# A change to a kernel

A Trainium2 kernel in raw Bass. Each change is traced through the code before it is run; then its result is given, and at the end why.

## The inputs

From the reference program:

~~~python
D_MODEL = 1024
BATCH = 1
SEQ = 128
DEPTH = 4
DEC_BATCH = 1
DEC_SEQ = 1024
PAST_LEN = 128
GRID_W = 64
N_MIXERS = 3
D_INNER = D_MODEL
RMS_EPS = 1e-6
RWKV_HEAD = 64
RWKV_HEADS = D_INNER // RWKV_HEAD
DECAY_LORA = 64
ICL_LORA = 64
GN_EPS = 64e-5
HEAD_DIM = 64
N_HEADS = D_INNER // HEAD_DIM
KV_HEADS = 4
Q_PER_KV = N_HEADS // KV_HEADS
ROPE_FREQS = HEAD_DIM // 4
ROPE_BASE = 10000.0
Q_BLOCK = 128
ATTN_IN_COLS = (N_HEADS + 2 * KV_HEADS) * HEAD_DIM + D_INNER
CONV_W = 3
N_LAYERS_A = (DEPTH + 2) // 3
N_LAYERS_B = (DEPTH + 1) // 3
N_LAYERS_C = DEPTH // 3
kernel_name = 'hybrid_rwkv7_gqa_shortconv_diffusion_step'
~~~

The reference program's inputs, by name, type and shape:

~~~text
x_prompt: float32 [1, 128, 1024]
x_sample: float32 [1, 1024, 1024]
state_rwkv: float32 [1, 2, 2, 16, 64, 64]
cache_k: float32 [1, 1, 128, 4, 64]
cache_v: float32 [1, 1, 128, 4, 64]
c: float32 [1, 1024]
c_ctx: float32 [1024]
norm_pre: float32 [4, 1024]
norm_post: float32 [4, 1024]
w_ada: float32 [4, 1024, 3072]
b_ada: float32 [4, 3072]
rwkv_mu: float32 [2, 6, 1024]
rwkv_w_in: float32 [2, 4, 1024, 1024]
rwkv_decay0: float32 [2, 2, 1024]
rwkv_decay1: float32 [2, 2, 1024, 64]
rwkv_decay2: float32 [2, 2, 64, 1024]
rwkv_icl0: float32 [2, 2, 1024]
rwkv_icl1: float32 [2, 2, 1024, 64]
rwkv_icl2: float32 [2, 2, 64, 1024]
rwkv_k_k: float32 [2, 1024]
rwkv_k_a: float32 [2, 1024]
rwkv_r_k: float32 [2, 16, 64]
rwkv_gn_w: float32 [2, 1024]
rwkv_gn_b: float32 [2, 1024]
rwkv_w_out: float32 [2, 1024, 1024]
attn_w_in: float32 [1, 1024, 2560]
attn_q_norm: float32 [1, 64]
attn_k_norm: float32 [1, 64]
attn_w_out: float32 [1, 1024, 1024]
conv_w_in: float32 [1, 1024, 4096]
conv_w: float32 [1, 3, 1024]
conv_b: float32 [1, 1024]
conv_w_out: float32 [1, 1024, 1024]
~~~

## The kernel

This version passes the check below. Parts that the changes do not touch are left out, as marked.

~~~python
from contextlib import ExitStack
import math
import numpy as np
import concourse.bass as bass
from concourse import mybir
from concourse.alu_op_type import AluOpType as ALU
ACT = mybir.ActivationFunctionType
F32 = mybir.dt.float32
P = 128
D = 1024
NB = D // P
CTX = 128
LAT = 1024
T = CTX + LAT
# ... lines 15 to 18 left out
HD = 64
# ... lines 20 to 22 left out
LEVELS = 7
# ... lines 24 to 26 left out
R_SW, R_A, R_R, R_K, R_KK, R_V = range(6)
class Core:
    pass
def build(nc, io, layers=(0, 1, 2, 3)):
# ... lines 31 to 37 left out
    with ctx:
# ... lines 39 to 44 left out
        g.ident = sb("ident", [P, P])
# ... lines 46 to 51 left out
        g.ps = ctx.enter_context(nc.psum_tensor("ps", [P, 8, 512], F32))
# ... lines 53 to 74 left out
    at = 0
# ... lines 76 to 83 left out
    at = chan_layout()[name] + i
# ... lines 85 to 102 left out
def phase_start(nc, g):
    io = g.io
    c = chan_layout()
    with ExitStack() as ctx:
        sem = Sems(nc, ctx)
# ... lines 108 to 112 left out
        at = 2 * wsz
        rows = g.arena[0:2, at:at + 3072]
# ... lines 115 to 194 left out
def phase_prenorm(nc, g, layer):
# ... lines 196 to 200 left out
    with ExitStack() as ctx:
        sem = Sems(nc, ctx)
# ... lines 203 to 231 left out
def load_slabs(sp, g, first, count, slab_in, proj_done, n0=0):
    def one(n, s, free=True):
        if free:
            sp.wait_ge(proj_done, n - WSLOTS + 1)
        src = g.io["w"][bass.ds(first - n0 + n, 1)].rearrange("o p k -> (o p) k")
# ... lines 237 to 257 left out
def project(pe, g, rhs, count, n0, slab_in, evacuated, proj_done):
    def one(n, u):
        s = (n0 + u) % WSLOTS
        bank = 3 * ((n0 + u) % 2)
# ... lines 262 to 285 left out
    at = 2 * (W_RWKV + NB)
# ... lines 287 to 290 left out
def phase_rwkv_project(nc, g, layer, j):
# ... lines 292 to 294 left out
    with ExitStack() as ctx:
        sem = Sems(nc, ctx)
# ... lines 297 to 313 left out
        def _(act):
            for m in range(4):
                arr = (A_R, A_K, A_V, A_G)[m]
                for b in range(NB):
# ... lines 318 to 324 left out
                    dst = g.scan_in[b::NB, arr].rearrange("t p n -> p t n")
# ... lines 326 to 354 left out
def phase_rwkv_lora(nc, g, j):
# ... lines 356 to 362 left out
    with ExitStack() as ctx:
        sem = Sems(nc, ctx)
        up_in, up_mm, up_sb, kc_ok, sq_ok, norm_mm, root_ok, clamp_ok, inv_ok, kk_ok = sem(
# ... lines 366 to 411 left out
        def _(act):
            for b in range(NB):
# ... lines 414 to 427 left out
                if b >= 2:
                    act.wait_ge(clamp_ok, b - 1)
                    act.wait_ge(inv_ok, b - 1)
# ... lines 431 to 434 left out
        def _(dve):
# ... lines 436 to 445 left out
            for b in range(NB):
# ... lines 447 to 449 left out
                nc.vector.tensor_scalar(root[b % 2], root[b % 2], 1e-12, None, ALU.max).then_inc(clamp_ok, 1)
                dve.wait_ge(clamp_ok, b + 1)
                if b >= 2:
                    dve.wait_ge(kk_stored[b % 2], 16 * (b // 2))
                nc.vector.reciprocal(inv[b % 2], root[b % 2]).then_inc(inv_ok, 1)
                dve.wait_ge(inv_ok, b + 1)
# ... lines 456 to 462 stand in the diff
    def take(*shape):
        n = int(np.prod(shape))
        ap = g.arena[:, at[0]:at[0] + n]
        at[0] += n
        assert at[0] <= 4 * NB * T
        names = "abcd"[:len(shape)]
        if len(shape) == 1:
            return ap
# ... lines 471 to 477 stand in the diff
    cum, d1, d0, kd, bb, eA, eR, eB = [take(4, P) for _ in range(8)]
# ... lines 479 to 486 stand in the diff
    hout = [stage[:, 1536 + i * 256:1792 + i * 256].rearrange("p (a b) -> p a b", a=4) for i in range(2)]
    def mask(name):
        return masks[:, MASKS[name]].rearrange("p (o d) n -> p o d n", o=1).to_broadcast([P, 2, 2, P])
    def sd(ap):
# ... lines 491 to 499 stand in the diff
    with ExitStack() as ctx:
# ... lines 501 to 509 stand in the diff
        block = ctx.enter_context(nc.Block())
        def each_pair(eng, fn):
            for q in range(6):
                fn(q, q % 2, q // 2)
            with eng.Fori(3, PAIRS // 2 - 1) as i:
                for p in range(2):
                    fn(2 * i + p, p, i)
            for q in range(PAIRS - 2, PAIRS):
                fn(q, q % 2, q // 2)
        known = lambda q: isinstance(q, int)
        @block.sync
        def _(sp):
            sp.dma_start(masks, io["masks"]).then_inc(const_in, 16)
            sp.dma_start(reset, io["reset"]).then_inc(const_in, 16)
            sp.dma_start(g.state[0:NB], io["state_in"][j]).then_inc(init_in, 16)
            def load_raw(q, p, i):
                for s in range(2):
                    n = 2 * q + s
                    back = (NB - 1 - n) if known(q) and q < CTX_PAIRS else ((NT + 1) * NB - 1) - n
                    f = lambda a0, a1, m: g.scan_in[bass.ds(m, 1), a0:a1].rearrange("o a p t -> p (o a) t")
                    sp.dma_start(raw[p][:, 0:6, 2 * s, :], f(A_SW0, A_V + 1, n)).then_inc(raw_in[p], 16)
                    sp.dma_start(raw[p][:, 2:6, 2 * s + 1, :], f(A_R, A_V + 1, back)).then_inc(raw_in[p], 16)
                    sp.dma_start(raw[p][:, 0:2, 2 * s + 1, :], f(A_SW1, A_A1 + 1, back)).then_inc(raw_in[p], 16)
                sp.dma_start(ka[p], io["ka"][j][bass.ds(q, 1)].rearrange("o p n -> (o p) n")).then_inc(raw_in[p], 16)
            load_raw(0, 0, 0)
            def pair(q, p, i):
                if not known(q) or q + 1 < PAIRS:
                    if not known(q) or q >= 1:
                        sp.wait_ge(tok_mm, 3 * q)
# ... lines 539 to 545 stand in the diff
                    sp.wait_ge(init_in, 16)
                    for_slot = 2 * q - NB
                    sp.dma_start(hin[p].rearrange("p (s d) n -> p s d n", s=2),
                                 g.state[bass.ds(for_slot, 2)].rearrange("s p d n -> p s d n")).then_inc(hin_in[p], 16)
# ... lines 550 to 646 stand in the diff
            chain_state(c, p)
            chain_y(c, p)
        @block.scalar
# ... lines 650 to 718 stand in the diff
                flat = lambda a: a.rearrange("p a n -> p (a n)")
                V.tensor_tensor_scan(flat(cum), reset, raw[p][:, R_SW].rearrange("p a n -> p (a n)"), 0.0, op0=ALU.mult, op1=ALU.add).then_inc(scan_ok, 1)
                dve.wait_ge(scan_ok, q + 1)
# ... lines 722 to 813 stand in the diff
            def prep(q, p):
# ... lines 815 to 823 stand in the diff
                    prep(q + 1, 1 - p)
            each_pair(pool, pair)
def phase_rwkv_finish(nc, g, j):
    og = g.big[0]
    load = [g.big[1], g.big[2]]
    YF, YB, RR, KK_, VV, GG, A0, A1 = range(8)
# ... lines 830 to 834 left out
    V, A = nc.vector, nc.scalar
    with ExitStack() as ctx:
        sem = Sems(nc, ctx)
        y_ok, mean_mm, yc_ok, sq_ok, var_mm, root_ok, inv_ok, yn_ok, ya_ok, as_ok, t_ok, kd_ok, p_ok, bonus_mm, bonus_ok, y2_ok, sig_ok, silu_ok, out_ok = sem(
            "y_ok", "mean_mm", "yc_ok", "sq_ok", "var_mm", "root_ok", "inv_ok", "yn_ok", "ya_ok", "as_ok", "t_ok", "kd_ok", "p_ok", "bonus_mm",
            "bonus_ok", "y2_ok", "sig_ok", "silu_ok", "out_ok")
        in_ = [sem(f"block_in{i}") for i in range(2)]
        block = ctx.enter_context(nc.Block())
        @block.sync
        def _(sp):
            for b in range(NB):
                if b >= 2:
                    sp.wait_ge(out_ok, b - 1)
                dst = lambda i: load[b % 2][:, i, :].rearrange("p (t n) -> p t n", n=P)
                sp.dma_start(dst(YF), g.scan_y[b::NB, :, 0].rearrange("t p n -> p t n")).then_inc(in_[b % 2], 16)
                sp.dma_start(dst(YB)[:, 0], g.scan_y[NB - 1 - b, :, 1]).then_inc(in_[b % 2], 16)
                for i in range(1, NT):
                    sp.dma_start(dst(YB)[:, i], g.scan_y[NB * (NT - i) + NB - 1 - b, :, 1]).then_inc(in_[b % 2], 16)
                for i, a in ((RR, A_R), (KK_, A_K), (VV, A_V), (GG, A_G), (A0, A_A0), (A1, A_A1)):
                    sp.dma_start(dst(i), g.scan_in[b::NB, a].rearrange("t p n -> p t n")).then_inc(in_[b % 2], 16)
        @block.tensor
        def _(pe):
            def heads(src, banks, done):
                for c in range(CH):
                    mm = pe.matmul(g.ps[:, banks + c, 0:CW] if banks < 6 else g.ps[:, 6, 0:CW], g.head_ones[:, :],
                                   src[:, c * CW:(c + 1) * CW], start=True, stop=True)
                mm.then_inc(done, 1)
            for b in range(NB):
                pe.wait_ge(y_ok, b + 1)
# ... lines 864 to 873 left out
        def _(act):
            for b in range(NB):
# ... lines 876 to 879 left out
                A.activation(sig, load[b % 2][:, GG, :], ACT.Sigmoid).then_inc(sig_ok, 1)
# ... lines 881 to 883 left out
                A.activation(sq, yy, ACT.Square).then_inc(sq_ok, 1)
                act.wait_ge(var_mm, b + 1)
                if b:
                    act.wait_ge(inv_ok, b)
                A.activation(as3(root), slot_view(g.ps[:, 0:3, :]), ACT.Sqrt, bias=g.eps[:, 0:1], scale=1.0 / HD).then_inc(root_ok, 1)
        @block.vector
        def _(dve):
            for b in range(NB):
# ... lines 892 to 895 left out
                V.tensor_tensor(yy, ld[:, YF, :], ld[:, YB, :], op=ALU.add).then_inc(y_ok, 1)
                dve.wait_ge(as_ok, b + 1)
                V.tensor_scalar(asum[b % 2], asum[b % 2], -2.0, ch(g, "k_a", 8 * j + b), ALU.add, ALU.mult).then_inc(t_ok, 1)
                dve.wait_ge(t_ok, b + 1)
                V.scalar_tensor_tensor(asum[b % 2], asum[b % 2], 2.0, ld[:, KK_, :], op0=ALU.add, op1=ALU.mult).then_inc(kd_ok, 1)
# ... lines 901 to 903 left out
                V.scalar_tensor_tensor(as3(yy), slot_view(g.ps[:, 0:3, :]), -1.0 / HD, as3(yy), op0=ALU.mult, op1=ALU.add).then_inc(yc_ok, 1)
# ... lines 905 to 940 left out
def phase_attention_project(nc, g):
# ... lines 942 to 946 left out
    V, A = nc.vector, nc.scalar
    QK = NB + 2
    with ExitStack() as ctx:
        sem = Sems(nc, ctx)
        v_in, tab_in, ctx_in, v_mm, v_ok, out_st, proj_done, sq_ok, norm_mm, rot_mm, ms_ok, root_ok, inv_ok, c_ok, s_ok, t_ok, q_ok, sig_ok, silu_ok, qw_ok = sem(
# ... lines 952 to 1059 left out
def phase_attention(nc, g):
    q, sg = g.big[1], g.big[2]
    keys, vals, _, _, _ = attn_memory(g)
# ... lines 1063 to 1068 left out
    V, A = nc.vector, nc.scalar
    SCALE = HD ** -0.5
    UNITS = 2 * NT
    rows = [slice(0, HD), slice(HD, P)]
    with ExitStack() as ctx:
        sem = Sems(nc, ctx)
        zero_ok, qz_ok, sc_mm, max_ok, bias_ok, exp_ok, rinv_ok, p_ok, tr_mm, tr_ok, pv_mm, o_ok = sem(
# ... lines 1076 to 1095 left out
        def _(pe):
# ... lines 1097 to 1111 left out
            def values(b, kv, u):
# ... lines 1113 to 1117 left out
                for m, (k0, kn) in enumerate(batches(t)):
                    bk = 6 + (batch_at(u) + m) % 2
# ... lines 1120 to 1150 left out
        def _(act):
            def head(b, u):
# ... lines 1153 to 1157 left out
                src = g.ps[:, 3 * s, 0:P] if t == 0 else slot_view(g.ps[:, 3 * s:3 * s + 3, :])
                dst = prob[s][:, 0:P] if t == 0 else as3(prob[s])
                A.activation(dst, src, ACT.Exp, bias=bias[s], scale=SCALE, accum_out=rsum[s]).then_inc(exp_ok, 1)
            def tail(b, u):
                t, s = u // 2, u % 2
                bt = BATCHES * b + batch_at(u)
                for m, (k0, kn) in enumerate(batches(t)):
                    act.wait_ge(tr_mm, bt + m + 1)
                    bk = 6 + (batch_at(u) + m) % 2
# ... lines 1167 to 1222 left out
def phase_conv(nc, g):
# ... lines 1224 to 1226 left out
    V, A = nc.vector, nc.scalar
    with ExitStack() as ctx:
        sem = Sems(nc, ctx)
        proj_done, evacuated, c_ok, u_ok, w1_ok, w0_ok, w2_ok, b_ok, sig_ok, silu_ok, out_ok = sem(
# ... lines 1231 to 1263 left out
        def _(dve):
            for b in range(NB):
# ... lines 1266 to 1275 left out
                for i, (_, a0, a1) in enumerate(token_ranges()):
                    V.scalar_tensor_tensor(cv[:, a0:a1 - 1], uu[:, a0 + 1:a1], w(2), cv[:, a0:a1 - 1], op0=ALU.mult, op1=ALU.add).then_inc(w2_ok, 1)
                dve.wait_ge(w2_ok, 2 * b + 2)
                V.tensor_copy(g.flag[:, 2:3], g.flag[:, 1:2]).then_inc(u_ok, 1)
# ... lines 1280 to 1285 left out
                dve.wait_ge(u_ok, b + 1)
                V.tensor_tensor(og[:, b, :], cv, gg, op=ALU.mult).then_inc(silu_ok, 1)
                dve.wait_ge(silu_ok, b + 1)
def residual(nc, g, ada, tmp, b, x_ok):
    for c, a0, a1 in token_ranges():
        nc.vector.scalar_tensor_tensor(g.x[:, b, a0:a1], tmp[:, b, a0:a1], ada[:, 16 + b, c:c + 1], g.x[:, b, a0:a1],
                                       op0=ALU.mult, op1=ALU.add).then_inc(x_ok, 1)
def phase_output(nc, g, layer):
# ... lines 1294 to 1302 left out
    V, A = nc.vector, nc.scalar
    with ExitStack() as ctx:
        sem = Sems(nc, ctx)
        proj_done, evacuated, sq_ok, sq_used, ms_ok, root_ok, rstd_ok, tmp_ok, x_ok = sem(
            "proj_done", "evacuated", "sq_ok", "sq_used", "ms_ok", "root_ok", "rstd_ok", "tmp_ok", "x_ok")
        slab_in = [sem(f"slab_in{i}") for i in range(WSLOTS)]
# ... lines 1309 to 1318 left out
        def _(act):
            for b in range(NB):
                act.wait_ge(proj_done, b + 1)
                A.copy(as3(m[:, b, :]), slot_view(g.ps[:, 3 * (b % 2):3 * (b % 2) + 3, :])).then_inc(evacuated, 1)
            act.wait_ge(evacuated, NB)
            for b in range(NB):
                if b >= 2:
                    act.wait_ge(sq_used, b - 1)
                A.activation(sq[b % 2], m[:, b, :], ACT.Square).then_inc(sq_ok, 1)
            act.wait_ge(ms_ok, 1)
            A.activation(root, ms, ACT.Sqrt).then_inc(root_ok, 1)
        @block.vector
        def _(dve):
            dve.wait_ge(sq_used, NB)
            V.tensor_scalar(as3(ms), slot_view(g.ps[:, 0:3, :]), 1.0 / D, RMS_EPS, ALU.mult, ALU.add).then_inc(ms_ok, 1)
# ... lines 1334 to 1352 left out
def constants():
    t = np.arange(P)
    row, col = t[:, None], t[None, :]
    out = {}
    masks = np.zeros((P, len(MASKS), 2, P), np.float32)
    def put(name, fwd, bwd):
        masks[:, MASKS[name], 0] = fwd
        masks[:, MASKS[name], 1] = bwd
    put("strict", row < col, row > col)
    put("incl", row <= col, row >= col)
# ... lines 1363 to 1371 stand in the diff
    reset[:, :, 0] = 0
    out["reset"] = reset.reshape(P, 4 * P)
    out["ident"] = np.eye(P, dtype=np.float32)
    out["ones"] = np.ones((P, P), np.float32)
    out["head_ones"] = (row // HD == col // HD).astype(np.float32)
    f = HD // 4
# ... lines 1378 to 1380 left out
    d = np.arange(P) % HD
# ... lines 1382 to 1392 left out
def columns(v):
    return np.asarray(v).reshape(-1, P).T
# ... lines 1395 to 1397 left out
def layout(i):
# ... lines 1399 to 1401 left out
    io["x"] = x.T.reshape(NB, P, T).transpose(1, 0, 2)
# ... lines 1403 to 1412 left out
    cols = np.concatenate([np.arange(h * HD, (h + 1) * HD) for h in order])
# ... lines 1414 to 1419 left out
    w += [slabs(wi[:, cols]), slabs(wi[:, D:D + 256]), slabs(wi[:, D + 512:][:, cols]), slabs(f["attn_w_out"][0][cols])]
# ... lines 1421 to 1424 left out
    for a, n in enumerate(("rwkv_decay2", "rwkv_icl2")):
# ... lines 1426 to 1431 left out
    st = f["state_rwkv"][0].transpose(0, 1, 2, 4, 3).reshape(2, 2, NB, P, HD)
    io["state_in"] = np.stack([st[:, 0], st[:, 1, ::-1]], 3)
    ka = f["rwkv_k_a"].reshape(2, NB, P)
    both = np.stack([ka, ka[:, ::-1]], -1)
    both = np.tile(both.reshape(2, 4, 2, P, 2), (1, NT, 1, 1, 1))
    io["ka"] = both.transpose(0, 1, 3, 2, 4).reshape(2, PAIRS, P, 4)
    return {k: np.ascontiguousarray(v) for k, v in io.items()}
OUTS = {"y": (P, NB, T), "state_out": (2, NB, P, 2, HD), "k_out": (P, 2, P), "v_out": (P, 256)}
def program(nc, arrays, **kw):
    io = {k: nc.dram_tensor(f"in_{k}", a.shape, F32, kind="ExternalInput").ap() for k, a in arrays.items()}
    io.update({k: nc.dram_tensor(f"out_{k}", s, F32, kind="ExternalOutput").ap() for k, s in OUTS.items()})
# ... lines 1443 to 1447 left out
    both = np.stack([fwd, bwd], 1).reshape(2, 2, 16, HD, HD).transpose(0, 1, 2, 4, 3)
# ... lines 1449 to 1460 left out
~~~

## The check

Each version is built for the chip and then run in the instruction-level simulator with its race detector on. The run must end, and the outputs must be finite and agree with the reference within bounds. A version can fail by a data race, a semaphore race, a deadlock, NaN or inf, wrong values, a read of memory that it has not written, or a refusal by the build. The simulator fills memory that was never written with NaN and refuses most reads of bytes that still belong to an earlier tile.

## Change 1, to the kernel above

~~~diff
--- before.py
+++ after.py
@@ -456,7 +456,7 @@
                 nc.vector.tensor_tensor(inv[b % 2], inv[b % 2], kc[b % 2], op=ALU.mult).then_inc(kk_ok, 1)
 PAIRS = NT * NB // 2
 CTX_PAIRS = NB // 2
-MASKS = {name: i for i, name in enumerate(("strict", "incl", "lv0", "lv0t", "lv1", "lv2", "lv3", "lv4", "lv5", "lv6", "eye"))}
+MASKS = {name: i for i, name in enumerate(("strict", "incl", "lv0t", "lv1", "lv2", "lv3", "lv4", "lv5", "eye"))}
 def phase_scan(nc, g, j):
     io = g.io
     at = [0]
@@ -471,7 +471,8 @@
         return ap.rearrange("p (%s) -> p %s" % (" ".join(names), " ".join(names)), **dict(zip(names, shape)))
     raw = [take(6, 4, P) for _ in range(2)]
     ka = [take(4) for _ in range(2)]
-    wA, wR, wK, wB = [[take(4, P) for _ in range(2)] for _ in range(4)]
+    wA, wR = [[take(4, P) for _ in range(2)] for _ in range(2)]
+    wB, wK = [[[take(4, P) for _h in range(2)] for _ in range(2)] for _ in range(2)]
     inv_t, tak_t, trb_t, trk_t = [[[take(4, P) for _h in range(2)] for _ in range(2)] for _ in range(4)]
     tokB, tokK, tokV = [[take(4, P) for _ in range(2)] for _ in range(3)]
     tab_t, X, XT, U = [[take(4, P) for _h in range(2)] for _ in range(4)]
@@ -479,8 +480,8 @@
     masks = take(len(MASKS), 2, P)
     reset = take(4 * P)
     f_in, f_out = [[take(4) for _ in range(2)] for _ in range(2)]
-    rhs_sb_, sa_sb_ = [[take(4, HD) for _h in range(2)] for _ in range(2)]
-    hs, hn = take(4, HD), take(4, HD)
+    rhs_sb, sa_sb, hs = take(4, P), take(4, P), take(4, P)
+    hn = take(4, HD)
     stage = g.stage[:, :, :].rearrange("p a b -> p (a b)")
     ystage = [stage[:, i * 512:(i + 1) * 512].rearrange("p (a b) -> p a b", a=4) for i in range(2)]
     hin = [stage[:, 1024 + i * 256:1280 + i * 256].rearrange("p (a b) -> p a b", a=4) for i in range(2)]
@@ -491,9 +492,11 @@
         return ap.rearrange("p (s d) n -> p s d n", s=2)
     def bank(i):
         return g.ps[:, i, :].rearrange("p (a n) -> p a n", a=4)
-    b_u, b_x, b_xt, b_ch = [[bank(2 * i), bank(2 * i + 1)] for i in range(4)]
-    ch_rhs = [g.ps[:, 6 + h, 0:256].rearrange("p (a n) -> p a n", a=4) for h in range(2)]
-    ch_sa = [g.ps[:, 6 + h, 256:512].rearrange("p (a n) -> p a n", a=4) for h in range(2)]
+    b_u, b_x, b_xt = [[bank(2 * i), bank(2 * i + 1)] for i in range(3)]
+    b_rhs, b_sa = bank(6), bank(7)
+    bk_rhs, bk_sa = [g.ps[:, 6 + i, :].rearrange("p (t a n) -> p t a n", t=2, a=4) for i in range(2)]
+    bk_rhs, bk_sa = [[bk[:, t] for t in range(2)] for bk in (bk_rhs, bk_sa)]
+    b_st = g.ps[:, 6, 0:256].rearrange("p (a n) -> p a n", a=4)
     rows = [slice(0, HD), slice(HD, P)]
     cols = rows
     V = nc.vector
@@ -501,9 +504,10 @@
         sem = Sems(nc, ctx)
         const_in, init_in, scan_ok, d1_ok, d0_ok, exp_ok, fac_ok, t_ok, kd_ok, b_ok, w_ok, wp_ok = sem(
             "const_in", "init_in", "scan_ok", "d1_ok", "d0_ok", "exp_ok", "fac_ok", "t_ok", "kd_ok", "b_ok", "w_ok", "wp_ok")
-        gram_mm, u_mm, x_mm, late_mm, tok_mm = sem("gram_mm", "u_mm", "x_mm", "late_mm", "tok_mm")
-        tab_ok, x0_ok, eye_ok, u_ok, xa_ok, xt_ok, late_ok, tok_ok = sem(
-            "tab_ok", "x0_ok", "eye_ok", "u_ok", "xa_ok", "xt_ok", "late_ok", "tok_ok")
+        gram_mm, x1_mm, u_mm, x_mm, t_mm, f_mm, late_mm, tok_mm = sem(
+            "gram_mm", "x1_mm", "u_mm", "x_mm", "t_mm", "f_mm", "late_mm", "tok_mm")
+        zero_ok, zero_k_ok, tab_ok, x0_ok, eye_ok, x1_ok, u_ok, xa_ok, xt_ok, u6_ok, inv_ok, late_ok, tok_ok = sem(
+            "zero_ok", "zero_k_ok", "tab_ok", "x0_ok", "eye_ok", "x1_ok", "u_ok", "xa_ok", "xt_ok", "u6_ok", "inv_ok", "late_ok", "tok_ok")
         rhs_mm, sa_mm, st_mm, y_mm, rhs_ok, sa_ok, y_ok, hs_ok, hn_ok, ho_ok = sem(
             "rhs_mm", "sa_mm", "st_mm", "y_mm", "rhs_ok", "sa_ok", "y_ok", "hs_ok", "hn_ok", "ho_ok")
         raw_in, hin_in, y_stored, h_stored = [[sem(f"{n}{i}") for i in range(2)] for n in ("raw_in", "hin_in", "y_stored", "h_stored")]
@@ -539,7 +543,7 @@
                     sp.wait_ge(init_in, 16)
                     load_raw(q + 1, 1 - p, 0)
                 if not known(q) or q >= CTX_PAIRS:
-                    sp.wait_ge(hs_ok, 4 * (q - 1))
+                    sp.wait_ge(hs_ok, 2 * (q - 1))
                     sp.wait_ge(init_in, 16)
                     if not known(q) or q >= 2 * CTX_PAIRS:
                         sp.wait_ge(h_stored[p], 16 * i - 16)
@@ -550,97 +554,137 @@
             each_pair(sp, pair)
         @block.tensor
         def _(pe):
-            def units():
-                return range(4)
+            U4 = range(4)
             def chain_rhs(c, p):
-                pe.wait_ge(hs_ok, 4 * c + 4)
-                pe.wait_ge(y_ok, 2 * c)
-                for h in range(2):
-                    for u in units():
-                        pe.matmul(ch_rhs[h][:, u, :], wA[p][rows[h], u, :], hs[rows[h], u, :], start=True, stop=False)
-                        mm = pe.matmul(ch_rhs[h][:, u, :], tak_t[p][h][:, u, :], tokV[p][:, u, cols[h]], start=False, stop=True)
-                    mm.then_inc(rhs_mm, 1)
+                pe.wait_ge(hs_ok, 2 * c + 2)
+                pe.wait_ge(hn_ok, 2 * c)
+                pe.wait_ge(tok_ok, 3 * c + 3)
+                for u in U4:
+                    pe.matmul(b_rhs[:, u, :], wA[p][:, u, :], hs[:, u, :], start=True, stop=False)
+                    for z in range(2):
+                        for h in range(2):
+                            mm = pe.matmul(b_rhs[rows[z], u, cols[h]], tak_t[p][h][:, u, cols[z]], tokV[p][:, u, cols[h]],
+                                           start=False, stop=h == 1)
+                mm.then_inc(rhs_mm, 1)
             def chain_sa(c, p):
-                for h in range(2):
-                    pe.wait_ge(rhs_ok, 2 * c + h + 1)
-                    for u in units():
-                        mm = pe.matmul(ch_sa[h][:, u, :], inv_t[p][h][:, u, :], rhs_sb_[h][:, u, :], start=True, stop=True)
-                    mm.then_inc(sa_mm, 1)
+                pe.wait_ge(rhs_ok, c + 1)
+                for u in U4:
+                    for h in range(2):
+                        for z in range(2):
+                            mm = pe.matmul(b_sa[rows[z], u, cols[h]], inv_t[p][h][:, u, cols[z]], rhs_sb[:, u, cols[h]],
+                                           start=True, stop=True)
+                mm.then_inc(sa_mm, 1)
             def chain_state(c, p):
-                for h in range(2):
-                    pe.wait_ge(sa_ok, 2 * c + h + 1)
-                    for u in units():
-                        pe.matmul(ch_rhs[h][rows[h], u, :], tokB[p][:, u, cols[h]], sa_sb_[h][:, u, :], start=True, stop=False)
-                        mm = pe.matmul(ch_rhs[h][rows[h], u, :], tokK[p][:, u, cols[h]], tokV[p][:, u, cols[h]], start=False, stop=True)
-                    mm.then_inc(st_mm, 1)
+                pe.wait_ge(sa_ok, c + 1)
+                for u in U4:
+                    for h in range(2):
+                        pe.matmul(b_st[rows[h], u, :], tokB[p][:, u, cols[h]], sa_sb[:, u, cols[h]], start=True, stop=False)
+                        mm = pe.matmul(b_st[rows[h], u, :], tokK[p][:, u, cols[h]], tokV[p][:, u, cols[h]], start=False, stop=True)
+                mm.then_inc(st_mm, 1)
             def chain_y(c, p):
-                for h in range(2):
-                    pe.wait_ge(hn_ok, 2 * c + h + 1)
-                    for u in units():
-                        out = b_ch[h][rows[h], u, :]
-                        pe.matmul(out, sa_sb_[h][:, u, :], trb_t[p][h][:, u, :], start=True, stop=False)
-                        pe.matmul(out, hs[rows[h], u, :], wR[p][rows[h], u, :], start=False, stop=False)
+                for u in U4:
+                    pe.matmul(b_sa[:, u, :], hs[:, u, :], wR[p][:, u, :], start=True, stop=False)
+                    for h in range(2):
+                        out = b_sa[rows[h], u, :]
+                        pe.matmul(out, sa_sb[:, u, cols[h]], trb_t[p][h][:, u, :], start=False, stop=False)
                         mm = pe.matmul(out, tokV[p][:, u, cols[h]], trk_t[p][h][:, u, :], start=False, stop=True)
-                    mm.then_inc(y_mm, 1)
+                mm.then_inc(y_mm, 1)
+            def tok_head(bk, p, h):
+                pe.wait_ge(const_in, 32)
+                for t, src in enumerate((wB, wK)):
+                    for u in U4:
+                        mm = pe.transpose(bk[t][:, u, :], src[p][h][rows[h], u, :], g.ident[rows[h], cols[h]])
+                mm.then_inc(tok_mm, 1)
             def pair(q, p, i):
                 chain = not known(q) or q >= 1
                 c = q - 1
-                pe.wait_ge(w_ok, 2 * q + 2)
-                pe.wait_ge(wp_ok, 2 * q + 2)
+                pe.wait_ge(w_ok, 3 * q + 3)
+                for h in range(2):
+                    if chain:
+                        pe.wait_ge(late_ok, 6 * q - 4 + h)
+                    for u in U4:
+                        mm = pe.matmul(b_u[h][:, u, :], wB[p][h][:, u, :], wA[p][:, u, :], start=True, stop=True)
+                    mm.then_inc(gram_mm, 1)
                 if chain:
-                    pe.wait_ge(tok_ok, 3 * q)
+                    chain_rhs(c, 1 - p)
+                if chain:
                     pe.wait_ge(late_ok, 6 * q)
                 for h in range(2):
-                    for u in units():
-                        mm = pe.matmul(b_u[h][:, u, :], wB[p][rows[h], u, :], wA[p][rows[h], u, :], start=True, stop=True)
-                    mm.then_inc(gram_mm, 1)
-                for h in range(2):
-                    for u in units():
-                        mm = pe.matmul(b_x[h][:, u, :], wA[p][rows[h], u, :], wB[p][rows[h], u, :], start=True, stop=True)
-                    mm.then_inc(gram_mm, 1)
-                for k in range(1, LEVELS):
+                    pe.wait_ge(eye_ok, 2 * q + h + 1)
+                    for u in U4:
+                        mm = pe.transpose(b_x[h][:, u, :], XT[h][:, u, :], g.ident[:, :])
+                    mm.then_inc(x1_mm, 1)
+                if chain:
+                    chain_sa(c, 1 - p)
+                for k in range(1, LEVELS - 1):
                     for h in range(2):
                         if k == 1:
-                            pe.wait_ge(tab_ok, 2 * q + h + 1)
-                            pe.wait_ge(eye_ok, 4 * q + 2 * h + 2)
+                            pe.wait_ge(x1_ok, 2 * q + h + 1)
                         else:
                             pe.wait_ge(xa_ok, 10 * q + 2 * (k - 2) + h + 1)
-                            pe.wait_ge(xt_ok, 12 * q + 2 * (k - 2) + h + 1)
-                        for u in units():
+                        for u in U4:
                             mm = pe.matmul(b_u[h][:, u, :], tab_t[h][:, u, :], X[h][:, u, :], start=True, stop=True)
                         mm.then_inc(u_mm, 1)
-                    if chain:
-                        {1: chain_rhs, 2: chain_sa, 3: chain_state, 4: chain_y}.get(k, lambda c, p: None)(c, 1 - p)
+                        if k > 1:
+                            for u in U4:
+                                mm = pe.transpose(b_xt[h][:, u, :], X[h][:, u, :], g.ident[:, :])
+                            mm.then_inc(t_mm, 1)
+                    if chain and k == 2:
+                        chain_state(c, 1 - p)
+                    if chain and k == 3:
+                        chain_y(c, 1 - p)
+                    if k == 4:
+                        if chain:
+                            pe.wait_ge(hn_ok, 2 * q)
+                        for u in U4:
+                            mm = pe.transpose(b_rhs[:, u, :], raw[p][:, R_V, u, :], g.ident[:, :])
+                        mm.then_inc(tok_mm, 1)
+                    if k == 5:
+                        if chain:
+                            pe.wait_ge(y_ok, q)
+                        pe.wait_ge(wp_ok, 3 * q + 3)
+                        tok_head(bk_sa, p, 0)
                     for h in range(2):
-                        pe.wait_ge(u_ok, 12 * q + 2 * (k - 1) + h + 1)
-                        if k < LEVELS - 1:
-                            for u in units():
-                                pe.matmul(b_x[h][:, u, :], XT[h][:, u, :], U[h][:, u, :], start=True, stop=True)
-                        for u in units():
-                            mm = pe.matmul(b_xt[h][:, u, :], U[h][:, u, :], XT[h][:, u, :], start=True, stop=True)
+                        pe.wait_ge(u_ok, 10 * q + 2 * (k - 1) + h + 1)
+                        if k > 1:
+                            pe.wait_ge(xt_ok, 10 * q + 2 * (k - 2) + h + 1)
+                        for u in U4:
+                            mm = pe.matmul(b_x[h][:, u, :], XT[h][:, u, :], U[h][:, u, :], start=True, stop=True)
                         mm.then_inc(x_mm, 1)
                 for h in range(2):
-                    for u in units():
-                        mm = pe.matmul(b_u[h][:, u, :], wK[p][rows[h], u, :], wA[p][rows[h], u, :], start=True, stop=True)
+                    pe.wait_ge(xa_ok, 10 * q + 8 + h + 1)
+                    for u in U4:
+                        d = u % 2
+                        mm = pe.matmul(b_u[h][rows[1 - d], u, 0:HD], tab_t[h][:, u, cols[1 - d]], X[h][:, u, cols[d]], start=True, stop=True)
+                    mm.then_inc(u_mm, 1)
+                    for u in U4:
+                        mm = pe.transpose(b_xt[h][:, u, :], X[h][:, u, :], g.ident[:, :])
+                    mm.then_inc(t_mm, 1)
+                pe.wait_ge(tok_ok, 3 * q + 1)
+                tok_head(bk_rhs, p, 1)
+                for h in range(2):
+                    pe.wait_ge(u6_ok, 4 * q + 2 * h + 2)
+                    pe.wait_ge(xt_ok, 10 * q + 8 + h + 1)
+                    for u in U4:
+                        d = u % 2
+                        mm = pe.matmul(b_x[h][rows[d], u, 0:HD], U[h][:, u, 0:HD], inv_t[p][h][:, u, cols[1 - d]], start=True, stop=True)
+                    mm.then_inc(f_mm, 1)
+                for h in range(2):
+                    for u in U4:
+                        mm = pe.matmul(b_u[h][:, u, :], wK[p][h][:, u, :], wA[p][:, u, :], start=True, stop=True)
                     mm.then_inc(late_mm, 1)
                 for h in range(2):
-                    for u in units():
-                        mm = pe.matmul(b_x[h][:, u, :], wB[p][rows[h], u, :], wR[p][rows[h], u, :], start=True, stop=True)
+                    for u in U4:
+                        mm = pe.matmul(b_xt[h][:, u, :], wB[p][h][:, u, :], wR[p][:, u, :], start=True, stop=True)
                     mm.then_inc(late_mm, 1)
                 for h in range(2):
-                    pe.wait_ge(xt_ok, 12 * q + 10 + h + 1)
-                    for u in units():
-                        mm = pe.matmul(b_xt[h][:, u, :], wK[p][rows[h], u, :], wR[p][rows[h], u, :], start=True, stop=True)
+                    pe.wait_ge(inv_ok, 4 * q + 2 * h + 2)
+                    for u in U4:
+                        mm = pe.matmul(b_x[h][:, u, :], wK[p][h][:, u, :], wR[p][:, u, :], start=True, stop=True)
                     mm.then_inc(late_mm, 1)
-                for t, (bk, src) in enumerate(((b_u[0], wB[p]), (b_u[1], wK[p]), (b_x[0], raw[p][:, R_V]))):
-                    pe.wait_ge(late_ok, 6 * q + t + 1)
-                    for u in units():
-                        mm = pe.transpose(bk[:, u, :], src[:, u, :], g.ident[:, :])
-                    mm.then_inc(tok_mm, 1)
             pe.wait_ge(const_in, 32)
             each_pair(pe, pair)
             c, p = PAIRS - 1, 1
-            pe.wait_ge(tok_ok, 3 * PAIRS)
             pe.wait_ge(late_ok, 6 * PAIRS)
             chain_rhs(c, p)
             chain_sa(c, p)
@@ -650,69 +694,98 @@
         def _(act):
             A = nc.scalar
             def chain_rhs(c):
-                for h in range(2):
-                    act.wait_ge(rhs_mm, 2 * c + h + 1)
-                    A.copy(rhs_sb_[h], ch_rhs[h]).then_inc(rhs_ok, 1)
+                act.wait_ge(rhs_mm, c + 1)
+                A.copy(rhs_sb, b_rhs).then_inc(rhs_ok, 1)
             def chain_sa(c):
-                for h in range(2):
-                    act.wait_ge(sa_mm, 2 * c + h + 1)
-                    act.wait_ge(y_mm, 2 * c)
-                    A.copy(sa_sb_[h], ch_sa[h]).then_inc(sa_ok, 1)
+                act.wait_ge(sa_mm, c + 1)
+                A.copy(sa_sb, b_sa).then_inc(sa_ok, 1)
             def chain_out(c, p, i, ctx_pair):
-                act.wait_ge(ho_ok, 4 * c + 4)
+                act.wait_ge(ho_ok, c + 1)
                 n = 2 * c
                 dst = (io["state_out"][j] if ctx_pair else g.state)[bass.ds(n, 2)].rearrange("s p d n -> p s d n")
                 act.dma_start(dst, hout[p].rearrange("p (s d) n -> p s d n", s=2)).then_inc(h_stored[p], 16)
-                for h in range(2):
-                    act.wait_ge(y_mm, 2 * c + h + 1)
-                    if h == 0:
-                        act.wait_ge(y_stored[p], 16 * i)
-                    A.copy(ystage[p][rows[h]], b_ch[h][rows[h]]).then_inc(y_ok, 1)
-                act.wait_ge(y_ok, 2 * c + 2)
+            def chain_y(c, p, i):
+                act.wait_ge(y_mm, c + 1)
+                act.wait_ge(y_stored[p], 16 * i)
+                A.copy(ystage[p], b_sa).then_inc(y_ok, 1)
+                act.wait_ge(y_ok, c + 1)
+                n = 2 * c
                 act.dma_start(g.scan_y[bass.ds(n, 2)].rearrange("s p d n -> p s d n"),
                               ystage[p].rearrange("p (s d) n -> p s d n", s=2)).then_inc(y_stored[p], 16)
-            def exps(q):
+            def exps(q, which=range(6)):
                 act.wait_ge(d0_ok, q + 1)
-                act.wait_ge(w_ok, 2 * q)
-                act.wait_ge(wp_ok, 2 * q)
+                act.wait_ge(w_ok, 3 * q)
+                act.wait_ge(wp_ok, 3 * q)
                 s_ = -DECAY_SCALE
-                for d, out, src, sign in ((0, eB, d1, -s_), (1, eB, d0, s_), (0, eA, d0, s_), (1, eA, d1, -s_),
-                                          (0, eR, d1, s_), (1, eR, d0, -s_)):
+                todo = ((0, eB, d1, -s_), (1, eA, d1, -s_), (0, eR, d1, s_), (1, eB, d0, s_), (0, eA, d0, s_), (1, eR, d0, -s_))
+                for e in which:
+                    d, out, src, sign = todo[e]
                     A.activation(sd(out)[:, :, d, :], sd(src)[:, :, d, :], ACT.Exp, scale=sign).then_inc(exp_ok, 1)
             def factors(q, p):
                 s_ = -DECAY_SCALE
                 for d, out, src, col in ((0, f_in[p], cum, HD - 1), (1, f_out[p], cum, HD - 1), (0, f_out[p], d1, P - 1), (1, f_in[p], d1, P - 1)):
                     A.activation(out.rearrange("p (s d) -> p s d", s=2)[:, :, d], sd(src)[:, :, d, col], ACT.Exp, scale=s_).then_inc(fac_ok, 1)
-            def tok(q, p):
-                for t, (bk, dst) in enumerate(((b_u[0], tokB[p]), (b_u[1], tokK[p]), (b_x[0], tokV[p]))):
-                    act.wait_ge(tok_mm, 3 * q + t + 1)
-                    A.copy(dst, bk).then_inc(tok_ok, 1)
+            def tok(q, t, bk, dst):
+                act.wait_ge(tok_mm, 3 * q + t + 1)
+                A.copy(dst, bk).then_inc(tok_ok, 1)
+            def tok_head(q, h, bk, p):
+                act.wait_ge(tok_mm, 3 * q + h + 2)
+                A.copy(tokB[p][:, :, cols[h]], bk[0])
+                A.copy(tokK[p][:, :, cols[h]], bk[1]).then_inc(tok_ok, 1)
             exps(0)
             factors(0, 0)
             def pair(q, p, i):
                 chain = not known(q) or q >= 1
                 c = q - 1
+                nxt = not known(q) or q + 1 < PAIRS
+                ci = i - 1 if p == 0 else i
                 if chain:
                     chain_rhs(c)
+                for h in range(2):
+                    act.wait_ge(x1_mm, 2 * q + h + 1)
+                    A.copy(X[h], b_x[h]).then_inc(x1_ok, 1)
+                if chain:
                     chain_sa(c)
-                if not known(q) or q + 1 < PAIRS:
-                    exps(q + 1)
-                if chain:
-                    chain_out(c, 1 - p, i - 1 if p == 0 else i, known(q) and c < CTX_PAIRS)
-                if not known(q) or q + 1 < PAIRS:
-                    factors(q + 1, 1 - p)
-                tok(q, p)
+                for k in range(2, LEVELS):
+                    for h in range(2):
+                        act.wait_ge(t_mm, 10 * q + 2 * (k - 2) + h + 1)
+                        if k == LEVELS - 1:
+                            for d in range(2):
+                                A.copy(sd(U[h])[rows[1 - d], :, d, 0:HD], sd(b_u[h])[rows[1 - d], :, d, 0:HD]).then_inc(u6_ok, 1)
+                        A.copy(XT[h] if k < LEVELS - 1 else inv_t[p][h], b_xt[h]).then_inc(xt_ok, 1)
+                    if k == 2 and nxt:
+                        exps(q + 1, range(2))
+                    if k == 3:
+                        if nxt:
+                            exps(q + 1, range(2, 6))
+                        if chain:
+                            chain_y(c, 1 - p, ci)
+                    if k == 4:
+                        if chain:
+                            chain_out(c, 1 - p, ci, known(q) and c < CTX_PAIRS)
+                        if nxt:
+                            factors(q + 1, 1 - p)
+                        tok(q, 0, b_rhs, tokV[p])
+                    if k == 5:
+                        tok_head(q, 0, bk_sa, p)
+                tok_head(q, 1, bk_rhs, p)
+                for h in range(2):
+                    act.wait_ge(f_mm, 2 * q + h + 1)
+                    act.wait_ge(xt_ok, 10 * q + 8 + h + 1)
+                    for d in range(2):
+                        A.copy(sd(inv_t[p][h])[rows[d], :, d, cols[1 - d]], sd(b_x[h])[rows[d], :, d, 0:HD]).then_inc(inv_ok, 1)
             each_pair(act, pair)
             c = PAIRS - 1
             chain_rhs(c)
             chain_sa(c)
             chain_out(c, 1, PAIRS // 2 - 1, False)
+            chain_y(c, 1, PAIRS // 2 - 1)
             for p in range(2):
                 act.wait_ge(y_stored[p], 16 * (PAIRS // 2))
                 act.wait_ge(h_stored[p], 16 * (PAIRS // 2))
         @block.vector
         def _(dve):
-            def prep_a(q, p, i):
+            def prep_decay(q, p, i):
                 dve.wait_ge(raw_in[p], 112 * i + 112)
                 dve.wait_ge(exp_ok, 6 * q)
                 dve.wait_ge(fac_ok, 4 * q)
@@ -722,92 +795,87 @@
                 V.tensor_tensor(d1, cum, cum[:, :, HD - 1:HD].to_broadcast([P, 4, P]), op=ALU.subtract).then_inc(d1_ok, 1)
                 dve.wait_ge(d1_ok, q + 1)
                 V.tensor_tensor(d0, d1, raw[p][:, R_SW], op=ALU.subtract).then_inc(d0_ok, 1)
-                dve.wait_ge(w_ok, 2 * q)
-                dve.wait_ge(wp_ok, 2 * q)
+            def prep_k(q, p):
+                dve.wait_ge(wp_ok, 3 * q)
                 for u in range(4):
                     V.tensor_scalar(kd[:, u, :], raw[p][:, R_A, u, :], -1.0, ka[p][:, u:u + 1], ALU.add, ALU.mult).then_inc(t_ok, 1)
                 dve.wait_ge(t_ok, 4 * q + 4)
                 V.scalar_tensor_tensor(kd, kd, 1.0, raw[p][:, R_K], op0=ALU.add, op1=ALU.mult).then_inc(kd_ok, 1)
+            def prep_ab(q, p):
                 V.tensor_tensor(bb, raw[p][:, R_KK], raw[p][:, R_A], op=ALU.mult).then_inc(b_ok, 1)
-            def prep_b(q, p):
+                dve.wait_ge(exp_ok, 6 * q + 6)
+                V.scalar_tensor_tensor(wA[p], raw[p][:, R_KK], -1.0, eA, op0=ALU.mult, op1=ALU.mult).then_inc(w_ok, 1)
                 dve.wait_ge(b_ok, q + 1)
-                dve.wait_ge(exp_ok, 6 * q + 2)
-                if not known(q) or q >= 2:
-                    dve.wait_ge(y_mm, 2 * q - 2)
-                V.tensor_tensor(wB[p], bb, eB, op=ALU.mult).then_inc(w_ok, 1)
-                dve.wait_ge(exp_ok, 6 * q + 4)
-                V.scalar_tensor_tensor(wA[p], raw[p][:, R_KK], -1.0, eA, op0=ALU.mult, op1=ALU.mult).then_inc(w_ok, 1)
+                for h in range(2):
+                    V.tensor_tensor(wB[p][h][rows[h]], bb[rows[h]], eB[rows[h]], op=ALU.mult).then_inc(w_ok, 1)
+            def wide(f, h):
+                return f[rows[h]].rearrange("p (a n) -> p a n", n=1).to_broadcast([HD, 4, HD])
             def start_state(c, p, i, ctx_pair):
-                dve.wait_ge(y_mm, 2 * c)
+                dve.wait_ge(y_mm, c)
                 dve.wait_ge(fac_ok, 4 * c + 4)
                 if not ctx_pair:
                     dve.wait_ge(hin_in[p], 16 * (i - CTX_PAIRS // 2) + 16)
-                for u in range(4):
+                for h in range(2):
                     if ctx_pair:
-                        V.memset(hs[:, u, :], 0.0).then_inc(hs_ok, 1)
+                        V.memset(hs[rows[h], :, cols[h]], 0.0).then_inc(hs_ok, 1)
                     else:
-                        V.tensor_scalar(hs[:, u, :], hin[p][:, u, :], f_in[p][:, u:u + 1], None, ALU.mult).then_inc(hs_ok, 1)
+                        V.tensor_tensor(hs[rows[h], :, cols[h]], hin[p][rows[h]], wide(f_in[p], h), op=ALU.mult).then_inc(hs_ok, 1)
             def new_state(c, p, i):
-                dve.wait_ge(hs_ok, 4 * c + 4)
-                dve.wait_ge(ho_ok, 4 * c)
-                for h in range(2):
-                    dve.wait_ge(st_mm, 2 * c + h + 1)
-                    V.tensor_tensor(hn[rows[h]], ch_rhs[h][rows[h]], hs[rows[h]], op=ALU.add).then_inc(hn_ok, 1)
+                dve.wait_ge(hs_ok, 2 * c + 2)
+                dve.wait_ge(ho_ok, c)
+                dve.wait_ge(st_mm, c + 1)
+                for h in range(2):
+                    V.tensor_tensor(hn[rows[h]], b_st[rows[h]], hs[rows[h], :, cols[h]], op=ALU.add).then_inc(hn_ok, 1)
                 dve.wait_ge(hn_ok, 2 * c + 2)
                 dve.wait_ge(h_stored[p], 16 * i)
-                for u in range(4):
-                    V.tensor_scalar(hout[p][:, u, :], hn[:, u, :], f_out[p][:, u:u + 1], None, ALU.mult).then_inc(ho_ok, 1)
+                V.tensor_tensor(hout[p], hn, f_out[p].rearrange("p (a n) -> p a n", n=1).to_broadcast([P, 4, HD]), op=ALU.mult).then_inc(ho_ok, 1)
             def pair(q, p, i):
                 chain = not known(q) or q >= 1
                 c = q - 1
                 ci = (i - 1 if p == 0 else i)
                 nxt = not known(q) or q + 1 < PAIRS
                 for h in range(2):
-                    dve.wait_ge(gram_mm, 4 * q + h + 1)
+                    dve.wait_ge(gram_mm, 2 * q + h + 1)
                     V.tensor_tensor(sd(tab_t[h]), sd(b_u[h]), mask("strict"), op=ALU.mult).then_inc(tab_ok, 1)
-                for h in range(2):
                     dve.wait_ge(tab_ok, 2 * q + h + 1)
                     V.tensor_tensor(sd(XT[h]), sd(tab_t[h]), mask("lv0t"), op=ALU.mult).then_inc(x0_ok, 1)
-                    dve.wait_ge(gram_mm, 4 * q + 2 + h + 1)
-                    V.tensor_tensor(sd(X[h]), sd(b_x[h]), mask("lv0"), op=ALU.mult).then_inc(x0_ok, 1)
-                for h in range(2):
-                    dve.wait_ge(x0_ok, 4 * q + 2 * h + 2)
+                    dve.wait_ge(x0_ok, 2 * q + h + 1)
                     V.tensor_tensor(sd(XT[h]), sd(XT[h]), mask("eye"), op=ALU.add).then_inc(eye_ok, 1)
-                    V.tensor_tensor(sd(X[h]), sd(X[h]), mask("eye"), op=ALU.add).then_inc(eye_ok, 1)
-                if chain:
-                    start_state(c, 1 - p, ci, known(q) and c < CTX_PAIRS)
-                for k in range(1, LEVELS):
+                for k in range(1, LEVELS - 1):
                     for h in range(2):
                         dve.wait_ge(u_mm, 12 * q + 2 * (k - 1) + h + 1)
-                        if k >= 2:
-                            dve.wait_ge(x_mm, 12 * q + 2 * (k - 2) + h + 1)
+                        if k == 1:
+                            dve.wait_ge(f_mm, 2 * q)
+                        else:
+                            dve.wait_ge(x_mm, 10 * q + 2 * (k - 2) + h + 1)
                         V.tensor_tensor(sd(U[h]), sd(b_u[h]), mask(f"lv{k}"), op=ALU.mult).then_inc(u_ok, 1)
                     for h in range(2):
-                        dve.wait_ge(x_mm, 12 * q + 2 * (k - 1) + h + 1)
-                        if k < LEVELS - 1:
-                            V.tensor_tensor(X[h], b_x[h], X[h], op=ALU.add).then_inc(xa_ok, 1)
-                            V.tensor_tensor(XT[h], b_xt[h], XT[h], op=ALU.add).then_inc(xt_ok, 1)
-                        else:
-                            if not known(q) or q >= 2:
-                                dve.wait_ge(sa_mm, 2 * q - 2)
-                            V.tensor_tensor(inv_t[p][h], b_xt[h], XT[h], op=ALU.add).then_inc(xt_ok, 1)
+                        dve.wait_ge(x_mm, 10 * q + 2 * (k - 1) + h + 1)
+                        V.tensor_tensor(X[h], b_x[h], X[h], op=ALU.add).then_inc(xa_ok, 1)
                     if k == 1 and nxt:
-                        prep_a(q + 1, 1 - p, i if p == 0 else i + 1)
+                        prep_decay(q + 1, 1 - p, i if p == 0 else i + 1)
+                    if k == 2 and nxt:
+                        prep_k(q + 1, 1 - p)
                     if k == 3 and chain:
                         new_state(c, 1 - p, ci)
                     if k == 5 and nxt:
-                        prep_b(q + 1, 1 - p)
-                if not known(q) or q >= 2:
-                    dve.wait_ge(y_mm, 2 * q - 2)
-                for t, (bk, dst, m) in enumerate(((b_u, tak_t, "strict"), (b_x, trb_t, "incl"), (b_xt, trk_t, "incl"))):
+                        dve.wait_ge(y_mm, q)
+                        prep_ab(q + 1, 1 - p)
+                start_state(q, p, i, known(q) and q < CTX_PAIRS)
+                for t, (bk, dst, m) in enumerate(((b_u, tak_t, "strict"), (b_xt, trb_t, "incl"), (b_x, trk_t, "incl"))):
                     for h in range(2):
                         dve.wait_ge(late_mm, 6 * q + 2 * t + h + 1)
                         V.tensor_tensor(sd(dst[p][h]), sd(bk[h]), mask(m), op=ALU.mult).then_inc(late_ok, 1)
+            V.memset(hs, 0.0).then_inc(zero_ok, 1)
+            for p in range(2):
+                for h in range(2):
+                    V.memset(wB[p][h], 0.0).then_inc(zero_ok, 1)
+            dve.wait_ge(zero_ok, 5)
             dve.wait_ge(const_in, 32)
-            prep_a(0, 0, 0)
-            prep_b(0, 0)
+            prep_decay(0, 0, 0)
+            prep_k(0, 0)
+            prep_ab(0, 0)
             each_pair(dve, pair)
-            start_state(PAIRS - 1, 1, PAIRS // 2 - 1, False)
             new_state(PAIRS - 1, 1, PAIRS // 2 - 1)
         @block.gpsimd
         def _(pool):
@@ -815,9 +883,15 @@
                 pool.wait_ge(kd_ok, q + 1)
                 pool.wait_ge(exp_ok, 6 * q + 6)
                 if not known(q) or q >= 2:
-                    pool.wait_ge(y_mm, 2 * q - 2)
-                nc.gpsimd.tensor_tensor(wK[p], kd, eB, op=ALU.mult).then_inc(wp_ok, 1)
+                    pool.wait_ge(y_mm, q - 1)
+                for h in range(2):
+                    nc.gpsimd.tensor_tensor(wK[p][h][rows[h]], kd[rows[h]], eB[rows[h]], op=ALU.mult).then_inc(wp_ok, 1)
+                pool.wait_ge(wp_ok, 3 * q + 2)
                 nc.gpsimd.tensor_tensor(wR[p], raw[p][:, R_R], eR, op=ALU.mult).then_inc(wp_ok, 1)
+            for p in range(2):
+                for h in range(2):
+                    nc.gpsimd.memset(wK[p][h], 0.0).then_inc(zero_k_ok, 1)
+            pool.wait_ge(zero_k_ok, 4)
             prep(0, 0)
             def pair(q, p, i):
                 if not known(q) or q + 1 < PAIRS:
@@ -1363,9 +1437,10 @@
     for k in range(LEVELS):
         n = 1 << k
         low = (row // n == col // n + 1) & ((row // n) % 2 == 1)
-        put(f"lv{k}", low, low.T)
         if k == 0:
             put("lv0t", low.T, low)
+        elif k < LEVELS - 1:
+            put(f"lv{k}", low, low.T)
     put("eye", row == col, row == col)
     out["masks"] = masks
     reset = np.ones((P, 4, P), np.float32)
~~~

### Trace

1. Hunks in order.
 - `MASKS` drops "lv0" and "lv6".
 - `wB`, `wK` become per-head [P,4,P] buffers; `rhs_sb`, `sa_sb`, `hs` become [P,4,P].
 - PSUM: `b_u` is banks 0,1; `b_x` 2,3; `b_xt` 4,5; `b_rhs` 6; `b_sa` 7; `b_st` is the first half of bank 6; `bk_rhs`/`bk_sa` are halves of 6 and 7.
 - Semaphores `x1_mm, t_mm, f_mm, zero_ok, zero_k_ok, x1_ok, u6_ok, inv_ok` are added.
 - SP: the `hs_ok` count becomes 2 per pair.
 - PE, ACT, DVE and Pool bodies are rewritten; `constants` writes fewer masks.

2. Space, in floats per partition. wB and wK gain 4 buffers of 512 = 2048. Chain buffers were 4·256 + 512 = 1536, now 3·512 + 256 = 1792, so +256. Masks lose 2·256 = 512. Net +1792.
 Total: raw 2·3072 = 6144; ka 8; wA, wR 2048; wB, wK 4096; inv/tak/trb/trk 16·512 = 8192; tok 6·512 = 3072; tab/X/XT/U 8·512 = 4096; eight scratch 4096; masks 9·256 = 2304; reset 512; f 16; chain 1792. Sum 36376. The limit `4 * NB * T` is 4·8·1152 = 36864, so it fits with 488 floats spare, given that the printed `take` lines are complete apart from the diff's unprinted gaps (one line holds `cum...eB`, counted).

3. Masks used: strict, incl, lv0t, lv1..lv5, eye. `put` writes lv0t at k=0 and lv1..lv5 for k below 6. The names match the nine in `MASKS`.

4. Zero halves. `wB[p][h]` is memset on DVE and `zero_ok` reaches 5 before prep. `wK` is memset on Pool behind `zero_k_ok` 4. `hs` is memset too. PE reads full wB after `w_ok >= 3q+3`, incremented later by DVE. For wK, PE waits `wp_ok` 3q+3 at k=5. All covered.

5. `w_ok` meets 3 per pair (wA, wB×2); `wp_ok` 3 (wK×2, wR). Pool's added wait `wp_ok >= 3q+2` is met by its own two. `prep(q)` on Pool waits `y_mm >= q-1`, which is chain q-2 done. That covers wR (chain_y) of the same slot. Old wK in slot p was last read by tok_head and late matmuls of pair q-2, before chain_y(q-2) in PE order.

6. Scan scratch. prep_decay(q+1) waits exp_ok 6(q+1) and fac_ok 4(q+1): ACT emitted exps(q) and factors(q) earlier. exps(q+1) waits w_ok 3(q+1), wp_ok 3(q+1): those are prep q products, done before. First halves `range(2)`: eB fwd, eA bwd. `d0_ok` q+2 comes from prep_decay at k=1 on DVE. prep_ab at DVE k=5 waits exp_ok 6q+12, which ACT emits at k=3. No cycle.

7. DVE waits by count. `u_mm`: k=1..5 gives 10, plus the final pair gives 12 per pair; DVE `12*q+2(k-1)+h+1` agrees. `x_mm` is 10; `u_ok` 10; `xa_ok` 10; `t_mm` k=2..5 gives 8, plus 2 = 10; `xt_ok` 10; ACT waits `10q+2(k-2)+h+1` for k=2..6, matching. `x1_mm` 2, `f_mm` 2, `u6_ok` 4, `inv_ok` 4. `tok_mm` and `tok_ok`: V, head 0, head 1 = 3. ACT tok_head h waits `3q+h+2`, right.

8. Chain ordering in PE pair q: chain_rhs(c) waits `hs_ok >= 2c+2`, and start_state(q) now ends DVE pair q before late masks, so c = q-1 is done. It waits `hn_ok 2c`: bank 6 last read as b_st. Also tok_ok 3c+3: bk_rhs copied. tak_t reads need late_ok: head 0/1 grams waited 6q-4+h, so late_ok up to 6q-3, and tak is the first two of six (6(q-1)+2 = 6q-4). Covered.

9. start_state(q) waits `y_mm >= q`, so chain_y(q-1) is done reading hs. new_state(c) at k=3 reads hs before that in DVE order; a DVE read then write in order with the `hn_ok` wait after. hin: SP waits `hs_ok 2(q-1)` before reloading hin[p], whose previous user was q-2, needing 2(q-2)+2 = 2(q-1). Right. The index `(i - CTX_PAIRS//2)` with CTX_PAIRS 4: q=4, i=2 gives 16. Right. Does the hin load for pair q wait for state stores q-4? `h_stored[p] 16*i-16` at q=8, i=4: 48 means stores 0..2 in that parity, q=0,2,4. for_slot 2q-NB = 8 is stored by q=4. Right.
 Is there a loop? ACT's chain_out(q-1) sits at k=4 of pair q; SP's pair(q) waits a store of q-4. No cycle.

10. `ho_ok` now one per pair; chain_out waits c+1. new_state's `h_stored[p] 16*i` uses p=1-p and ci. Fine; `ho_ok >= c` covers hn reuse.

11. chain_y(c): PE reads hs without any wait on hn_ok, writes bank 7 after chain_sa. `sa_ok` was waited in chain_state, so ACT has drained b_sa. Bank 6 is b_st, DVE-read after st_mm; PE then writes bank 6 at k=4 after hn_ok 2q. Bank 7: at k=5 PE waits y_ok q. chain_sa writes bank 7 after chain q-1's tok_head(0) copy: chain_rhs waited tok_ok 3c+3. Good. b_st writes follow `sa_ok`, after rhs_ok drained bank 6.

12. Accumulation flags in chain_rhs: start=True on full [P,128] of u, then partial adds with start=False. The skill's PSUM page says `first_mm` clears the bits of the whole bank over the written quadrants, so u+1's start clears u's bits only after u has finished; data stay. Adds on rows[z], cols[h] fall on set bits. chain_y adds in halves over all 128 columns likewise. chain_state: each output is start then add, closed in sequence per rows/u. Fine.

13. Values of chain_rhs: wA full × hs block-diagonal gives per-head wA·hs in cols[h]. tak_t[p][h] columns cols[z] give output rows z. Correct. chain_y: hs as lhsT yields rows[h] = head h. Correct.

14. PSUM banks 0..5 cross-engine. At k=1, PE writes b_u after tab_ok? PE waits x1_ok; ACT's x1 copy followed x1_mm, which followed eye_ok, hence tab_ok: DVE has read b_u. b_u at k=2 writes after xa_ok, behind u_ok. b_x[h] at k≥1: last read was x1 copy or DVE X add, waited through x1_ok / xa_ok. b_xt: transpose at k=2 into b_xt after late_ok 6q; at k=3 after x_mm's wait `xt_ok` of k=2. Good.

15. U[h] write on DVE at level k waits x_mm of k-1; at k=1 it waits f_mm 2q, covering the last U read. U6 writes by ACT touch rows[1-d], cols 0:HD, while the f matmul reads `U[h][:, u, 0:HD]` on all 128 partitions. Rows[d] hold lv5-masked values: are they harmful?

16. Question: do U's rows[d] contribute junk? For d=0 rows 0..63, columns 0..63 hold level-5 U. The contraction is with `inv_t[h][:, u, cols[1-d]]`, a block-diagonal transposed inverse before level 6: its column block 1-d is nonzero only in rows[1-d]; rows[d] are exact zero. Finite times zero is zero. 

17. Same test on the other level-6 operands: `X[:, u, cols[d]]` is block diagonal, so `tab_t[:, cols[1-d]]` times it yields only the cross block. Output lands at `rows[1-d]`, columns 0:HD, exactly what ACT copies. f then lands at `rows[d]` and ACT adds it into `inv_t` cols[1-d], previously zero, so a copy suffices. `f_mm` precedes that copy, so no read of `inv_t` is pending.

18. `tok_head` on PE: input is [64,128], identity `ident[rows[h], cols[h]]` is [64,64], output [128,64]; shapes fit. Head 0 goes to bank 7, head 1 to bank 6, so row tiles do not share a bank in flight. On ACT the first copy carries no increment, only the second does; the skill says ScalarE queues are strict FIFO, and completion order of two copies is not spelled out beyond that. This is the weakest link: PE reads `tokB` after a signal of the later copy.

19. Engine rules: Pool touches only SBUF. `wide(f_in[p], h)` and `hin[p][rows[h]]` start in the same quadrant. PSUM is one input per DVE instruction. Pool memset and partial writes are separated by waits.

20. Tail: PE's last chain waits `late_ok 6*PAIRS`, with `tok_ok` now inside chain_rhs. DVE runs new_state(PAIRS-1), start_state having run in the last pair. ACT issues chain_out, then chain_y, and waits both stores. Counts end consistently.

21. No fault was found. The riskiest access is ACT's level-6 writes to `U` and `inv_t`, closed by `pe.wait_ge(u6_ok, 4 * q + 2 * h + 2)` and `act.wait_ge(f_mm, ...)`. What remains is the unsignalled first copy in `tok_head`. The forecast is a pass.

Verdict before the run: it passes the check (chance of passing: 80 in 100).

### Result

The version passed the check.

## Why change 1 passed

A near version failed with a data race:

~~~text
PsumBankConflict: PSUM bank conflict (core 0): PE WRITE(ps) and the earlier PE WRITE(ps) both use PSUM bank 7, partitions 0-31, and nothing orders them: the earlier instruction is PE instruction #1376 and engine PE is only synchronized with PE instructions through #1356. PSUM collision: two Tensor Engine matmuls from different row tiles (stationary operands at SBUF partitions 0 and 64, tiling mode 64x128) write the same PSUM bank quadrant (partitions 0-127 and 0-127) without ordering. The PE array runs different row tiles of one tiling mode concurrently; on trn2 this is NRT error 1004 (PSUM_COLLISION) at 4 or more fp32 columns per matmul and silently wrong sums at 1-2 columns.
[cut]
~~~

From that version to this one (the hunks that bear on the fault; one other is left out):

~~~diff
--- before.py
+++ after.py
@@ -495,4 +495,6 @@
     b_u, b_x, b_xt = [[bank(2 * i), bank(2 * i + 1)] for i in range(3)]
     b_rhs, b_sa = bank(6), bank(7)
+    bk_rhs, bk_sa = [g.ps[:, 6 + i, :].rearrange("p (t a n) -> p t a n", t=2, a=4) for i in range(2)]
+    bk_rhs, bk_sa = [[bk[:, t] for t in range(2)] for bk in (bk_rhs, bk_sa)]
     b_st = g.ps[:, 6, 0:256].rearrange("p (a n) -> p a n", a=4)
     rows = [slice(0, HD), slice(HD, P)]
@@ -588,9 +590,9 @@
                         mm = pe.matmul(out, tokV[p][:, u, cols[h]], trk_t[p][h][:, u, :], start=False, stop=True)
                 mm.then_inc(y_mm, 1)
-            def tok_split(bk, src):
+            def tok_head(bk, p, h):
                 pe.wait_ge(const_in, 32)
-                for h in range(2):
+                for t, src in enumerate((wB, wK)):
                     for u in U4:
-                        mm = pe.transpose(bk[:, u, cols[h]], src[h][rows[h], u, :], g.ident[rows[h], cols[h]])
+                        mm = pe.transpose(bk[t][:, u, :], src[p][h][rows[h], u, :], g.ident[rows[h], cols[h]])
                 mm.then_inc(tok_mm, 1)
             def pair(q, p, i):
@@ -641,5 +643,6 @@
                         if chain:
                             pe.wait_ge(y_ok, q)
-                        tok_split(b_sa, wB[p])
+                        pe.wait_ge(wp_ok, 3 * q + 3)
+                        tok_head(bk_sa, p, 0)
                     for h in range(2):
                         pe.wait_ge(u_ok, 10 * q + 2 * (k - 1) + h + 1)
@@ -658,7 +661,6 @@
                         mm = pe.transpose(b_xt[h][:, u, :], X[h][:, u, :], g.ident[:, :])
                     mm.then_inc(t_mm, 1)
-                pe.wait_ge(wp_ok, 3 * q + 3)
                 pe.wait_ge(tok_ok, 3 * q + 1)
-                tok_split(b_rhs, wK[p])
+                tok_head(bk_rhs, p, 1)
                 for h in range(2):
                     pe.wait_ge(u6_ok, 4 * q + 2 * h + 2)
@@ -727,4 +729,8 @@
                 act.wait_ge(tok_mm, 3 * q + t + 1)
                 A.copy(dst, bk).then_inc(tok_ok, 1)
+            def tok_head(q, h, bk, p):
+                act.wait_ge(tok_mm, 3 * q + h + 2)
+                A.copy(tokB[p][:, :, cols[h]], bk[0])
+                A.copy(tokK[p][:, :, cols[h]], bk[1]).then_inc(tok_ok, 1)
             exps(0)
             factors(0, 0)
@@ -762,6 +768,6 @@
                         tok(q, 0, b_rhs, tokV[p])
                     if k == 5:
-                        tok(q, 1, b_sa, tokB[p])
-                tok(q, 2, b_rhs, tokK[p])
+                        tok_head(q, 0, bk_sa, p)
+                tok_head(q, 1, bk_rhs, p)
                 for h in range(2):
                     act.wait_ge(f_mm, 2 * q + h + 1)
~~~

The easiest place to break was moving `wB` and `wK` to token layout. Each transpose there reads only 64 SBUF partitions, `rows[h]`, so head 0 and head 1 are different row tiles of the array.

The PSUM page and the message state the rule: different row tiles must not write one bank and quadrant concurrently, and software must order them. PE program order is not enough.

The near version's `tok_split(b_sa, wB[p])` looped over both heads into `bk[:, u, cols[h]]` with no wait between. `b_sa` is bank 7, and the message gives bank 7 with operands at partitions 0 and 64 in mode 64x128, so those transposes are the pair: the other matmuls into bank 7, in `chain_sa` and `chain_y`, take 128-partition operands. The same helper filled bank 6 from `wK`.

Here `tok_head(bk_sa, p, 0)` sends head 0 of both sources to bank 7, and `tok_head(bk_rhs, p, 1)` sends head 1 to bank 6. Each bank then sees one row tile. Before reuse, `pe.wait_ge(y_ok, q)` and `pe.wait_ge(tok_ok, 3 * q + 1)` guard the two banks, and `chain_rhs` waits `tok_ok` at 3c+3.

The other matmuls into these banks contract all 128 partitions, with zero halves in `hs`.

The trace in hindsight. The forecast was right. Step 18 decided it: "Head 0 goes to bank 7, head 1 to bank 6", which is the arrangement that the near version lacked. Steps 8 and 11 supplied most of the waits around both banks. The space sum of 36376 against 36864 and the counts of 12 `u_mm`, 10 `x_mm` and 3 `tok_ok` per pair recount correctly. Step 18's doubt about the unsignalled first `A.copy` in `tok_head` raised no report from the simulator; that settles the check, not the chip. Step 2 rested on the `take` calls in the printed lines being complete, and the pass agrees with it.

To carry over. When transposes or matmuls are narrowed to 64-partition operands, list the row tile of each write to a PSUM bank and quadrant, and where different row tiles of one tiling mode would write the same bank and quadrant, give them different banks or order them by a wait or an explicit drain.
